# A change to a kernel

A Trainium2 kernel in raw Bass. Each change is traced through the code before it is run; then its result is given, and at the end why.

## The inputs

From the reference program:

~~~python
D_MODEL = 1024
BATCH = 1
SEQ = 256
DEPTH = 2
A_HEADS = 16
A_KV_HEADS = 4
A_HEAD_DIM = 64
A_REP = A_HEADS // A_KV_HEADS
IDX_HEADS = 8
IDX_DIM = 64
IDX_TOPK_MAX = 256
Q_BLOCK = 128
A_Q = A_HEADS * A_HEAD_DIM
A_KV = A_KV_HEADS * A_HEAD_DIM
A_IN = A_Q + 2 * A_KV + IDX_HEADS * IDX_DIM + IDX_DIM + IDX_HEADS
A_SPLITS = (A_Q, A_Q + A_KV, A_Q + 2 * A_KV, A_Q + 2 * A_KV + IDX_HEADS * IDX_DIM,
            A_Q + 2 * A_KV + IDX_HEADS * IDX_DIM + IDX_DIM)
B_HEADS = 4
B_DK = D_MODEL // 2 // B_HEADS
B_DV = D_MODEL // B_HEADS
B_GATE_RANK = 16
B_GATE_TAU = 16.0
B_CHUNK = 64
B_QK = B_HEADS * B_DK
B_V = B_HEADS * B_DV
B_IN = 2 * B_QK + 2 * B_V + B_GATE_RANK
B_SPLITS = (B_QK, 2 * B_QK, 2 * B_QK + B_V, 2 * B_QK + 2 * B_V)
D_FF = 4 * D_MODEL
ROPE_THETA = 500000.0
ROT_DIM = A_HEAD_DIM // 4
LN_EPS = 1e-5
RMS_EPS = 1e-6
DN_ALPHA = (2 * DEPTH) ** 0.25
DN_BETA = (8 * DEPTH) ** -0.25
N_A_LAYERS = (DEPTH + 1) // 2
N_B_LAYERS = DEPTH // 2
DEPTH_2 = 1
def setup_inputs(seed=0):
    out = dict(first_inputs(seed))
    for name, value in second_inputs(seed + 1).items():
        if name != "x":
            out[name + "_2"] = value
    return out
def setup_inputs(seed=0):
    import zlib
    import numpy as np
    out = dict(_drawn_inputs(seed))
    spreads = {}
    factors = {'b_b_a': 4.426,
     'b_g_norm': 8.0,
     'b_fgt_2': 32.856,
     'lam_q1_2': 4.431,
     'lam_k1_2': 3.186,
     'lam_k2_2': 2.822,
     'diff_norm_2': 2.768,
     'b_glu_2': 7.302,
     'conv_dw_b_2': 3.971,
     'conv_ln_g_2': 2.797,
     'conv_ln_b_2': 8.0,
     'b_gate_2': 8.0,
     'ffn_dw_b_2': 3.892}
    for name, (base, spread) in spreads.items():
        noise = np.random.default_rng([zlib.crc32(name.encode()), seed]).standard_normal(out[name].shape)
        drawn = base * np.exp(spread * noise) if base else spread * noise
        out[name] = __import__('jax').numpy.asarray(drawn.astype(out[name].dtype))
    for name, factor in factors.items():
        out[name] = (out[name] * factor).astype(out[name].dtype)
    return out
~~~

## The kernel

This version passes the check below. Parts that the changes do not touch are left out, as marked.

~~~python
import numpy as np
import concourse.bass as bass
from concourse import mybir
from concourse.alu_op_type import AluOpType as ALU
from contextlib import ExitStack
P = 128
S = 256
D = 1024
DB = D // P
RING = 4
UT = 16
UW = UT * P
AHEAD = 3
# ... lines 14 to 20 left out
FB = 22
# ... lines 22 to 30 left out
UNITS = [("iq", 2), ("k", 1), ("v", 1), ("q", 4), ("ao", 4),
# ... lines 32 to 39 left out
COUNT = dict(UNITS)
U0 = {}
NU = 0
for _name, _n in UNITS:
    U0[_name] = NU
# ... lines 45 to 47 left out
def plan():
    job, last, n = {}, {}, [0]
    def add(name, i=0, unit=None, banks=1):
# ... lines 51 to 57 left out
    def norm(name, mean=False):
        if mean:
            add(name + "_mean")
        add(name + "_sq"); add(name + "_rstd")
# ... lines 62 to 116 left out
JOB, LAST = plan()
# ... lines 118 to 156 left out
def build(nc, units_d, x_d, mem_d, pos_d, vec_d, const_d, narrow_a_d, narrow_b_d, narrow_f_d, w_a2_d, b_fgt_d, lam_d, out_d):
# ... lines 158 to 161 left out
    with ctx:
        def sem(name):
            return ctx.enter_context(nc.semaphore(name))
        def sbuf(name, shape, dt=f32, where=ctx):
            return where.enter_context(nc.sbuf_tensor(name, shape, dt))
        raw = [sbuf(f"raw{i}", [P, UW]) for i in range(RING)]
        whi = [sbuf(f"whi{i}", [P, UW], f32r) for i in range(RING)]
        wlo = [sbuf(f"wlo{i}", [P, UW], f32r) for i in range(RING)]
        h = sbuf("h", [P, DB, S])
        z = sbuf("z", [P, DB, S])
# ... lines 172 to 184 stand in the diff
        def vcol(name, i=0):
            return vec[:, COL[name] + i:COL[name] + i + 1]
        ident, ones = const("ident"), const("ones", 0, P)
        lg = [sbuf(f"lg{i}", [P, 2, S]) for i in range(2)]
        pr = [sbuf(f"pr{i}", [P, 2, S]) for i in range(2)]
        pT = [sbuf(f"pT{i}", [P, 4, P]) for i in range(2)]
        nmax = sbuf("nmax", [P, 2, 2])
        rsum = sbuf("rsum", [P, 2, 2])
        rinv = sbuf("rinv", [P, 2])
        squares_of = pr + lg
        shsq = pT[0][0:1, 0:2, :].rearrange("p a s -> p (a s)")
        def stage(*tensors):
            with ExitStack() as own:
                return [sbuf(t[0], t[1], t[2] if len(t) > 2 else f32, own) for t in tensors]
# ... lines 199 to 236 left out
        lin = [ctx.enter_context(nc.psum_tensor(f"lin{i}", [P, 2, S], f32)) for i in range(RING)]
# ... lines 238 to 242 left out
        job_done = sem("job_done")
        evac = [sem(f"evac{i}") for i in range(RING)]
# ... lines 245 to 257 left out
        z_summed, centered, squared, normed = sem("z_summed"), sem("centered"), sem("squared"), sem("normed")
        shifted, near_squared, near_added, shift_squared = sem("shifted"), sem("near_squared"), sem("near_added"), sem("shift_squared")
        paired, scaled, inv_ready = sem("paired"), sem("scaled"), sem("inv_ready")
# ... lines 261 to 272 left out
        def counts(events):
            n, out = 0, {}
            for name, k in events:
                out[name] = n
                n += k
# ... lines 278 to 290 stand in the diff
        SUMMED = {ln: 8 * i for ln, i in LN.items()}
        NEAR = counts([("ln0", 5), ("ln1", 6), ("ln2", 5), ("ln3", 6)])
        ADDED = {ln: 5 * i for ln, i in LN.items()}
        def per(n, g, step):
            return n if g is None else n + g * step
        def low_ready(eng, u, g=None):
            if u in POOL_LOWS:
                eng.wait_ge(pool_lo_ready, u - POOL_LOWS[0] + 1)
            elif u in DMA_LOWS:
# ... lines 300 to 302 left out
        def evacuated(eng, j, g=None):
            eng.wait_ge(evac[j % RING], per(j // RING + 1, g, 1))
        def filled(eng, j, g=None):
            eng.wait_ge(job_done, per(j + 1, g, RING))
# ... lines 307 to 309 left out
            def link(self, ins):
                ins.then_inc(self.sem, 1)
                self.n += 1
                self.eng.wait_ge(self.sem, per(self.n, self.g, self.step))
# ... lines 314 to 322 left out
        UNITS_ATT = [("D", j, t) for j in range(4) for t in range(2)] \
# ... lines 324 to 336 left out
        def att_scores(u, m):
            bank, at = (m, 0) if UNITS_ATT[u][0] == "D" else (u % 2, S * m)
# ... lines 339 to 341 left out
        block = ctx.enter_context(nc.Block())
        @block.sync
        def _(sp):
# ... lines 345 to 362 left out
            for c in range(4):
                sp.wait_ge(normed, NORMED["post_ffn"] + c + 1)
# ... lines 365 to 386 left out
        def _(pe):
            mm = nc.tensor.matmul
            def bank(j, g=None):
                if j >= RING:
                    evacuated(pe, j - RING, g)
                return lin[j % RING]
# ... lines 393 to 400 left out
            def unit_up(u, j, g=None):
# ... lines 402 to 406 left out
                last.then_inc(job_done, 1)
            def unit_first(u, j, event, g=None):
# ... lines 409 to 427 left out
                with_low(3).then_inc(job_done, 1)
            def near_sum(ln):
                pe.wait_ge(z_summed, SUMMED[ln] + 4)
                mm(bank(JOB[ln + "_shift", 0])[:, 0, :], ones, zsum[:], start=True, stop=True).then_inc(job_done, 1)
            def unit_narrow(u, j, ln=None, two_jobs=False):
                arrived(u)
                for m in range(2):
# ... lines 435 to 438 left out
                    if m or two_jobs:
                        last.then_inc(job_done, 1)
# ... lines 441 to 447 left out
            def unit_down(u, j, first, g=None, ln=None):
                arrived(u, g)
                o = bank(j, g)
                for k in range(UT):
                    if ln and k == UT // 2:
                        near_sum(ln)
                    if first is not None and k % 2 == 0:
                        pe.wait_ge(flo, first + k // 2 + 1)
                    last = three(o[:, 0, :], tile(u, k), (fh[:, k, :], fl[:, k, :]), k == 0, k == UT - 1)
                last.then_inc(job_done, 1)
            def unit_tok(u, j):
# ... lines 459 to 464 left out
                last.then_inc(job_done, 1)
            def unit_wide(u, j, a):
                arrived(u)
                for b in range(2):
                    o = bank(j + b)
# ... lines 470 to 472 left out
                    last.then_inc(job_done, 1)
            def ups(name, event=None):
                for i in range(COUNT[name]):
                    if event and i == 0:
                        unit_first(U0[name], JOB[name, 0], event)
                    else:
                        unit_up(U0[name] + i, JOB[name, i])
            def have(event, n=4):
                pe.wait_ge(split_lo, SPLIT[event] + n)
# ... lines 482 to 496 stand in the diff
                    else:
# ... lines 498 to 504 stand in the diff
                for n in range(heads):
                    for t in range(2):
                        col = 2 * (i * heads + n) + t
                        last = mm(o[:, n, t * P:(t + 1) * P], inv[:, col:col + 1].broadcast_to([P, P]), ident, start=True, stop=True)
                last.then_inc(job_done, 1)
            def norm(name, idle=6):
                keep_warm(idle)
                square_sum(name)
                keep_warm(2)
                spread(name)
                keep_warm(11)
            def layer_norm(name):
                keep_warm(5)
                pe.wait_ge(z_summed, SUMMED[name] + DB)
                mm(bank(JOB[name + "_mean", 0])[:, 0, :], ones, zsum[:], start=True, stop=True).then_inc(job_done, 1)
                pe.wait_ge(near_added, ADDED[name] + 5)
                o = bank(JOB[name + "_sq", 0])
                token_sum(o, 0, squares_of[0][:, 0, :], True, False)
                keep_warm(1)
# ... lines 524 to 530 stand in the diff
                keep_warm(8)
            def att_logits(u):
                k, i, t = UNITS_ATT[u]
                if free_after(u, "FX"):
                    pe.wait_ge(neg_ready, free_after(u, "FX"))
                for m in range(2):
                    o = att_scores(u, m)
                    w = att_keys(u, m)
                    q = slice((m if t is None else t) * P, (m if t is None else t) * P + P)
                    if k == "D":
                        r = slice(64 * m, 64 * m + 64)
                        last = mm(o, aqT[r, i, q], akT[r, i, 0:w], start=True, stop=True)
                    else:
                        last = mm(o, xqT[:, i, q], xkT[:, i, :], start=True, stop=True)
                last.then_inc(lg_ready, 1)
            def forget_logits(u):
                pe.wait_ge(neg_ready, u)
                i = UNITS_ATT[u][1]
                for m in range(2):
# ... lines 550 to 554 left out
                    for e in range(2):
                        r, col = slice(64 * e, 64 * e + 8), 64 * e + i + e
# ... lines 557 to 602 left out
            def pair_scores(p):
# ... lines 604 to 606 left out
                for m in range(2):
                    w, q = P * (m + 1), slice(m * P, m * P + P)
                    for e in range(2):
# ... lines 610 to 612 left out
                        if m:
                            last.then_inc(job_done, 1)
# ... lines 615 to 644 left out
            last.then_inc(job_done, 1)
# ... lines 646 to 651 left out
            last.then_inc(job_done, 1)
            def rope(r, raw_jobs, src):
# ... lines 654 to 657 left out
                mm(o[:, 0:n, :], const("perm"), src, start=True, stop=True).then_inc(job_done, 1)
# ... lines 659 to 663 left out
            for i in range(6):
# ... lines 665 to 673 left out
                last.then_inc(job_done, 1)
# ... lines 675 to 716 left out
            pe.wait_ge(normed, NORMED["ln1"] + 4)
# ... lines 718 to 720 left out
            last.then_inc(job_done, 1)
            evacuated(pe, JOB["alow", 0])
            for i in range(2):
# ... lines 724 to 727 left out
                last.then_inc(job_done, 1)
            def level(l):
# ... lines 730 to 738 left out
                last.then_inc(job_done, 1)
            def states():
# ... lines 741 to 744 left out
                for c in range(3):
                    t, r = c // 2, slice(64 * (c % 2), 64 * (c % 2) + 64)
                    for i in range(2):
# ... lines 748 to 751 left out
                        last.then_inc(state_psum if c else job_done, 1)
# ... lines 753 to 782 left out
            for i in range(4):
                if i == 3:
                    pe.wait_ge(kd_ready, 1)
                    for t in range(2):
# ... lines 787 to 789 left out
                        last.then_inc(job_done, 1)
# ... lines 791 to 798 left out
                if l == 2:
                    states()
            in_chunks()
            unit_up(U0["gr"] + 3, JOB["gr", 3])
            o = bank(JOB["gla_sq", 0])
# ... lines 804 to 810 stand in the diff
                spread("gla", i, 2)
            keep_warm(9)
            narrow_units("go", "ln2", "go")
            layer_norm("ln2")
            mlp(1)
            norm("pre_mix")
            ups("aq", "mix")
            pe.wait_ge(mix_loaded, 48)
            o = bank(JOB["fg", 0])
            for k in range(DB):
                last = mm(o[0:8, 0, :], narrow_f[:, k, :], z[:, k, :], start=k == 0, stop=k == DB - 1)
            last.then_inc(job_done, 1)
# ... lines 823 to 839 left out
            att_step(10, ATT0["D"], 16)
            for i in range(1, 4):
                unit_up(U0["gate0"] + i, JOB["gate0", i])
                att_step(10 + i, ATT0["D"], 16)
                if i == 1:
# ... lines 845 to 851 stand in the diff
                    spread("ya", 1, 2)
            def branch(n, b, i):
                if i == 0:
                    pe.wait_ge(b_lo, 2 * n + 2)
                unit_wide(U0[f"br{b}"] + i, JOB[f"br{b}", i], (bhi, blo))
# ... lines 857 to 864 left out
            for i in range(4):
                unit_up(U0["gate1"] + i, JOB["gate1", i])
                if i == 1:
# ... lines 868 to 871 left out
                    last.then_inc(job_done, 1)
# ... lines 873 to 913 left out
            for c in range(2):
                have("xo", c + 1)
                for b in range(2):
                    for m in range(2):
                        for k in (2 * c, 2 * c + 1):
                            last = three(banks[b][:, m, :], tile(U0["xo"], (2 * b + m) * 4 + k), (xh[:, k, :], xl[:, k, :]), m == k == 0, m == 1 and k == 3)
                    if c:
                        last.then_inc(job_done, 1)
            unit_wide(U0["xo"] + 1, JOB["xo", 1], (xh, xl))
            norm("post_x", 0)
            norm("pre_ffn")
            unit_first(U0["fu"], JOB["fu", 0], "ffn")
            unit_up(U0["fu"] + 1, JOB["fu", 1])
            with pe.Fori(0, (FB - 2) // RING) as g:
                for i in range(2, 2 + RING):
                    unit_up(U0["fu"] + i, JOB["fu", i], g)
            for n in range(DB * FB):
                i, k = divmod(n, FB)
                if n % UT == 0:
                    arrived(U0["fd"] + n // UT)
                if k == 0:
                    o = bank(JOB["fd", i])
                if i == 0:
                    pe.wait_ge(ff_lo, k + 1)
# ... lines 938 to 944 stand in the diff
            chain = Chain(act, act_step)
            eps_ln, eps_rms, one = const("ln_eps"), const("rms_eps"), const("one")
            def two(t, c):
                return t[:, 2 * c:2 * c + 2, :]
            def high_part(u, g=None, used=None):
                if u >= NU:
                    return
                act.wait_ge(raw_full[u % RING], per(16 * (u // RING + 1), g, 16))
                if u >= RING:
                    act.wait_ge(job_done, per(LAST[u - RING] + 1 if used is None else used, g, RING))
                if u in DMA_LOWS:
                    f(wlo[u % RING][:], raw[u % RING][:], ACT.Copy, scale=-1.0).then_inc(negated, 1)
                f(whi[u % RING][:], raw[u % RING][:], ACT.Copy).then_inc(hi_ready, 1)
            def unit(name, i):
                high_part(U0[name] + i + AHEAD)
                filled(act, JOB[name, i])
            def passed(name):
                for i in range(COUNT[name]):
                    high_part(U0[name] + i + AHEAD)
            def copy(name, i, dst, scale=1.0):
                unit(name, i)
                j = JOB[name, i]
                f(dst, lin[j % RING][:], ACT.Copy, scale=scale).then_inc(evac[j % RING], 1)
            def split(event, src, ready, n=4):
                for c in range(n):
                    ready(c)
                    f(two(xh, c), two(src, c), ACT.Copy).then_inc(split_hi, 1)
            def squares(name, src, ready, n=4, bias=None):
                for c in range(n):
                    ready(c)
                    if bias is None:
                        last = f(squares_of[c][:], two(src, c), ACT.Square)
                    else:
                        for m in range(2):
# ... lines 979 to 991 stand in the diff
                return lambda c: act.wait_ge(normed, NORMED[name] + c + 1)
            def is_centered(name, n=4):
                return lambda c: act.wait_ge(centered, CENTERED[name] + c + 1) if c < n - 1 else evacuated(act, JOB[name + "_mean", 0])
            def near_squares(name, ready, blocks):
                ready()
                c, m = blocks[0] // 2, blocks[0] % 2
                f(squares_of[c][:, m:m + len(blocks), :], z[:, blocks[0]:blocks[0] + len(blocks), :], ACT.Square).then_inc(near_squared, 1)
            def is_shifted(name, c):
                return lambda: act.wait_ge(shifted, 4 * LN[name] + 3 + c)
            def layer_norm(name, event, bias):
                j = JOB[name + "_mean", 0]
                filled(act, j)
                f(shsq, lin[j % RING][0:1, 0, :], ACT.Square, scale=D ** -0.5).then_inc(shift_squared, 1)
# ... lines 1005 to 1020 left out
            def att_transposed(u):
# ... lines 1022 to 1025 left out
                f(pT[u % 2][:, 0:n, :], att[2][:, 0:n * P].rearrange("p (n q) -> p n q", q=P), ACT.Copy).then_inc(pT_sb, 1)
            def att_result(u):
# ... lines 1028 to 1032 left out
                f(att_out(u), att[3][:, 0:n * P], ACT.Copy).then_inc(o_done, 2 if k == "F" else 1)
# ... lines 1034 to 1047 left out
            f(iwT[64:72, :], lin[j % RING][64:72, 0, :], ACT.Copy).then_inc(iw_rows, 1)
            for r in (0, 64):
                last = f(ikT[r:r + 64, 0, :], lin[j % RING][0:64, 0, :], ACT.Copy)
            last.then_inc(evac[j % RING], 1)
# ... lines 1052 to 1060 left out
            f(iw[:], lin[j % RING][:, :, 0:8], ACT.Copy, scale=8 ** -0.5).then_inc(evac[j % RING], 1)
            copy("k", 0, kT[:])
            for i in range(6):
# ... lines 1064 to 1069 left out
                f(rbuf[i % 2][:], lin[j % RING][:].rearrange("p a s -> p (a s)"), ACT.Relu, scale=64 ** -0.5).then_inc(evac[j % RING], 1)
            act.wait_ge(roped, 4)
            f(kswap[0:64, :, :], kT[64:128, :, :], ACT.Copy).then_inc(kswapped, 1)
            f(kswap[64:128, :, :], kT[0:64, :, :], ACT.Copy).then_inc(kswapped, 1)
# ... lines 1074 to 1084 left out
            def pair_transposed(p):
# ... lines 1086 to 1088 left out
                f(apT[2 * (p % 2)][:, 0:3, :], att[0][:, 0:3 * P].rearrange("p (n q) -> p n q", q=P), ACT.Copy).then_inc(a_pT_sb[0], 1)
            def pair_result(p):
                act.wait_ge(a_pv_psum, p + 1)
                f(qT[:, p, :], att[2 + p % 2][:, 0:S], ACT.Copy).then_inc(a_done, 1)
# ... lines 1093 to 1113 left out
            def mlp(layer):
                for half in range(2):
                    up, dn = f"up{layer}{half}", f"dn{layer}{half}"
                    base = 8 * (2 * layer + half)
                    with act.Fori(0, 2) as g:
                        for i in range(RING):
# ... lines 1120 to 1122 left out
                            f(relu[i % 2][:], lin[j % RING][:], ACT.Relu).then_inc(evac[j % RING], 1)
                            act.wait_ge(sqr_done, per(base + i + 1, g, RING))
                            f(fh[:, bass.ds(g * 8 + 2 * i, 2), :], sqr[i % 2][:], ACT.Copy).then_inc(fhi, 1)
# ... lines 1126 to 1149 left out
            f(alow[:], lin[j % RING][0:16, 0, :], ACT.Copy).then_inc(evac[j % RING], 1)
# ... lines 1151 to 1161 left out
            for i in range(2):
                f(two(decay, i), two(decay, i), ACT.Ln, bias=one).then_inc(softplus, 1)
            def gla_fill(name, i):
                unit(name, i)
                f(two(rgate, i), lin[JOB[name, i] % RING][:], ACT.Tanh, scale=0.5).then_inc(gr_tanh, 1)
# ... lines 1167 to 1169 left out
            for i in range(4):
# ... lines 1171 to 1176 left out
                elif i == 2:
                    for t in range(2):
                        j = JOB["kd", t]
                        filled(act, j)
                        f(pr[t][:].rearrange("p a s -> p (a s)"), lin[j % RING][:].rearrange("p a s -> p (a s)"), ACT.Copy).then_inc(evac[j % RING], 1)
            for l in range(6):
                if l < 5:
                    level_decay(l + 1)
                if l == 2:
                    for i in range(2):
                        j = JOB["state", i]
                        filled(act, j)
                        f(state0[i], lin[j % RING][:], ACT.Copy).then_inc(evac[j % RING], 1)
# ... lines 1190 to 1193 left out
            for i in range(2):
                for half in range(2):
                    act.wait_ge(gla_out, 2 * i + half + 1)
                    f(qk[:, 4 * i:4 * i + 4, :].rearrange("p b (t c s) -> p b t c s", t=2, c=2)[:, :, :, half, :],
                      att[2 * half + i][:].rearrange("p (b t s) -> p b t s", t=2, s=64), ACT.Copy).then_inc(gla_read, 1)
            for hd in range(4):
                act.wait_ge(gla_read, 2 if hd < 2 else 4)
                f(two(z, hd), two(qk, hd), ACT.Square).then_inc(gla_squared, 1)
# ... lines 1202 to 1218 left out
            f(fc[0:8, :], fc[0:8, :], ACT.Ln, bias=one[0:8, :]).then_inc(fg_soft, 1)
# ... lines 1220 to 1230 left out
            def branch_split(n, src, ready):
                for c in range(2):
                    ready(c)
                    f(two(bhi, c), two(src, c), ACT.Copy).then_inc(b_hi, 1)
            def gates(b, i):
                unit(f"gate{b}", i)
                j = JOB[f"gate{b}", i]
                for m in range(2):
                    col = b * 8 + 2 * i + m
                    last = f(gate[:, 2 * i + m, :], lin[j % RING][:, m, :], ACT.Tanh, scale=0.5, bias=hvec[:, col:col + 1])
                last.then_inc(evac[j % RING], 1)
            for s in range(10):
                if s < 4:
                    unit("c", s)
                    j = JOB["c", s]
                    if s % 2 == 0:
# ... lines 1247 to 1250 left out
                        last.then_inc(evac[j % RING], 1)
                else:
# ... lines 1253 to 1255 left out
                    if i % 3 == 0:
                        if i:
                            evacuated(act, JOB["s", i - 2])
                        f(mtmp[1][:], lin[j % RING][:], ACT.Copy).then_inc(evac[j % RING], 1)
                    elif i % 3 == 2:
                        f(two(sgate, i // 3), lin[j % RING][:], ACT.Copy).then_inc(evac[j % RING], 1)
# ... lines 1262 to 1265 left out
            for i in range(2):
                f(two(z, i), two(aqT, i), ACT.Square).then_inc(ya_squared, 1)
# ... lines 1268 to 1310 left out
            for i in range(4):
# ... lines 1312 to 1314 left out
                if i == 0:
                    squares("mem", memT, lambda c: act.wait_ge(mem_loaded, 16))
            split("mem", memT, is_scaled("mem"))
            squares("post_mix", z, lambda c: evacuated(act, JOB["out", c]))
            copy("xk", 0, two(xkT, 0))
            deviation("post_mix", D, eps_rms)
            copy("xk", 1, two(xkT, 1))
            copy("xv", 0, xv_tok[:, :, 0:S])
            squares("pre_x", h, is_normed("post_mix"))
            deviation("pre_x", D, eps_rms)
            copy("xv", 1, xv_tok[:, :, S:2 * S])
            split("xq", z, is_scaled("pre_x"))
            copy("xq", 0, two(xqT, 0))
            att_step(0, ATT0["X"], 4)
            copy("xq", 1, two(xqT, 1))
# ... lines 1330 to 1342 stand in the diff
            split("ffn", z, is_scaled("pre_ffn"))
            for s in range(FB + 2):
                if s < FB:
                    u = s
                    unit("fu", u)
# ... lines 1348 to 1350 left out
                    f(fpad[u % 2][:, :, 2:], lin[j % RING][:], ACT.Copy).then_inc(evac[j % RING], 1)
                    evacuated(act, j)
                    for m in range(2):
                        b = FB * m + u
                        last = f(fconv[:, u % 2, m, :], fpad[u % 2][:, m, 0:S], ACT.Identity, scale=vcol("ffn_dw_2", b), bias=vcol("ffn_dw_b_2", b))
                    last.then_inc(ff_tap, 1)
                if 1 <= s < FB + 1:
                    u = s - 1
                    act.wait_ge(ff_conv, u + 1)
                    f(fth[:, u % 2, :], fconv[:, u % 2, 0, :], ACT.Tanh, scale=0.5).then_inc(ff_tanh, 1)
                if s >= 2:
# ... lines 1362 to 1370 stand in the diff
            v = nc.vector
            chain = Chain(dve, dve_step)
            link = chain.link
            def two(t, c):
                return t[:, 2 * c:2 * c + 2, :]
            def over(row, n=2):
                return row[:, None, :].broadcast_to([P, n, S])
            def psum(j, g=None):
                filled(dve, j, g)
                return lin[j % RING]
            def read_out(ins, j):
                ins.then_inc(evac[j % RING], 1)
            def low_part(u, g=None):
                if u < NU and u not in DMA_LOWS:
# ... lines 1385 to 1392 left out
            def inverse(name, n=2):
                for c in PAIRS.get(name, ()):
                    dve.wait_ge(squared, SQUARED[name] + c + 1)
# ... lines 1396 to 1399 left out
            def center(name, t, width, n=4):
                j = JOB[name + "_mean", 0]
                p = psum(j)
                for c in range(n):
                    ins = v.scalar_tensor_tensor(out=two(t, c), in0=over(p[:, 0, :]), scalar=-1.0 / width, in1=two(t, c), op0=ALU.mult, op1=ALU.add)
# ... lines 1405 to 1411 left out
            def scale(name, c, src, dst, g_name, i=0):
                j = JOB[name + "_rstd", 0]
                p = psum(j)
                for m in (2 * c, 2 * c + 1):
                    ins = v.scalar_tensor_tensor(out=dst[:, m, :], in0=src[:, m, :], scalar=vcol(g_name, i + m), in1=p[:, 0, :], op0=ALU.mult, op1=ALU.mult)
                if c < 3:
                    ins.then_inc(scaled, 1)
                else:
                    read_out(ins, j)
            def layer_norm(name, layer, event, g_name, b_name):
                def bias(m):
                    return vcol(b_name, DB * layer + m)
                def low_biased(c):
                    dve.wait_ge(split_hi, SPLIT[event] + c + 1)
                    for m in (2 * c, 2 * c + 1):
                        ins = v.scalar_tensor_tensor(out=xl[:, m, :], in0=z[:, m, :], scalar=bias(m), in1=xh[:, m, :].bitcast(f32), op0=ALU.add, op1=ALU.subtract)
# ... lines 1428 to 1431 left out
                for c in range(4):
                    ins = v.scalar_tensor_tensor(out=two(z, c), in0=over(p[:, 0, :]), scalar=-1.0 / D, in1=two(z, c), op0=ALU.mult, op1=ALU.add)
# ... lines 1434 to 1446 left out
                dve.wait_ge(scaled, SCALED[name] + 3)
                evacuated(dve, JOB[name + "_rstd", 0])
                for m in range(DB):
                    ins = v.tensor_scalar(h[:, m, :], z[:, m, :], bias(m), None, ALU.add)
                    if m % 2:
                        ins.then_inc(normed, 1)
                link(v.memset(zsum[:], 0.0))
                dve.wait_ge(normed, NORMED[name] + 4)
# ... lines 1455 to 1457 left out
                    scale(name, c, src, dst, g_name)
                    if c:
                        low(event, dst, c - 1)
                low(event, dst, 3)
            def rms_residual(name, g_name):
# ... lines 1463 to 1477 stand in the diff
                dve.wait_ge(z_summed, n)
            def near_shift(ln, src, alpha):
                j = JOB[ln + "_shift", 0]
                p = psum(j)
                for n, c in enumerate((2, 3, 0, 1)):
                    v.scalar_tensor_tensor(out=two(z, c), in0=over(p[:, 0, :]), scalar=-2.0 / D / (alpha if c >= 2 else 1.0),
                                           in1=two(src if c >= 2 else z, c), op0=ALU.mult, op1=ALU.add).then_inc(shifted, 1)
                read_out(v.scalar_tensor_tensor(out=zsum[:], in0=p[:, 0, :], scalar=-8.0 / D, in1=zsum[:], op0=ALU.mult, op1=ALU.add), j)
                evacuated(dve, j)
                dve.wait_ge(shifted, 4 * LN[ln] + 4)
            def add_squares(ln, n, squares, a, b):
                dve.wait_ge(near_squared, NEAR[ln] + squares)
# ... lines 1490 to 1584 left out
            for i in range(6):
# ... lines 1586 to 1588 left out
                for n, hd in enumerate(heads):
                    first = i in (0, 2) and n == 0
                    ins = v.scalar_tensor_tensor(out=work[:, t, 0:w], in0=rbuf[i % 2][:, n * w:(n + 1) * w], scalar=iw[:, t, hd:hd + 1],
# ... lines 1592 to 1723 left out
            def level_pairs(l):
# ... lines 1725 to 1730 left out
                for side, src in ((0, gkT), (1, gqT)):
                    part = [t.rearrange("p a (n two w) -> p (a n) two w", two=2, w=half)[:, :, side, :] for t in (qk[:, 4 * (l % 2):4 * (l % 2) + 4, :], src[:], decay[:])]
                    ins = v.tensor_tensor(part[0], part[1], part[2], ALU.mult)
# ... lines 1734 to 1758 left out
            def carry(c):
                for i in range(2):
# ... lines 1761 to 1765 left out
                    for n in range(2):
                        hd = 2 * i + n
                        ins = v.scalar_tensor_tensor(out=state_of(c, hd), in0=state_of(c - 1, hd), scalar=b_exp[:, hd, c * 64 + 63:c * 64 + 64],
# ... lines 1769 to 1788 left out
            def gated(hd):
                dve.wait_ge(gla_read, 2 * (hd // 2) + 2)
                for dv in range(2):
                    m = 2 * hd + dv
                    ins = v.scalar_tensor_tensor(out=rgate[:, m, :], in0=rgate[:, m, :], scalar=vcol("b_g_norm", dv), in1=qk[:, m, :], op0=ALU.mult, op1=ALU.mult)
# ... lines 1794 to 1802 left out
            for hd in range(4):
                j = JOB["gla_rstd", hd // 2]
                p = psum(j)
                if hd % 2:
                    ins = v.scalar_tensor_tensor(out=two(qk, hd), in0=two(rgate, hd), scalar=0.5, in1=over(p[:, 1, :]), op0=ALU.mult, op1=ALU.mult)
                    read_out(ins, j)
                else:
                    ins = v.scalar_tensor_tensor(out=two(qk, hd), in0=two(rgate, hd), scalar=0.5, in1=over(p[:, 0, :]), op0=ALU.mult, op1=ALU.mult)
# ... lines 1811 to 1839 left out
            def conv_taps(n0, n1):
                for n in range(n0, min(n1, 4 * CONV_K)):
# ... lines 1842 to 1847 left out
                    else:
                        ins = v.scalar_tensor_tensor(out=conv[:, b, :], in0=x, scalar=w, in1=conv[:, b, :], op0=ALU.mult, op1=ALU.add)
# ... lines 1850 to 1867 left out
            def branch_sum(n, b, i, event=None):
                for c in (2 * i, 2 * i + 1):
# ... lines 1870 to 1875 left out
                    else:
                        ins = v.scalar_tensor_tensor(out=two(z, c), in0=t[:], scalar=0.5, in1=two(z, c), op0=ALU.mult, op1=ALU.add)
# ... lines 1878 to 1882 left out
            for s in range(10):
                next_low(*(("c", s) if s < 4 else ("s", s - 4)))
                if s < 4 and s % 2:
# ... lines 1886 to 1889 left out
                    for m in range(2):
                        b = s - 1 + m
                        ins = v.scalar_tensor_tensor(out=upad[:, b, CPAD:], in0=p[:, m, :], scalar=vcol("b_glu_2", b), in1=mtmp[0][:, m, :], op0=ALU.add, op1=ALU.mult)
# ... lines 1893 to 1908 left out
            for i in range(1, 4):
# ... lines 1910 to 1913 left out
                elif i == 3:
                    for c in range(2):
                        j = JOB["ya_rstd", c]
                        p = psum(j)
                        for n in range(2):
                            hd = 2 * c + n
                            ins = v.scalar_tensor_tensor(out=aqT[:, hd, :], in0=aqT[:, hd, :], scalar=hvec[:, 40:41], in1=p[:, n, :], op0=ALU.mult, op1=ALU.mult)
# ... lines 1921 to 1949 left out
            for b in range(4):
                ins = v.scalar_tensor_tensor(out=conv[:, b, :], in0=conv[:, b, :], scalar=vcol("conv_ln_g_2", b), in1=p[:, 0, :], op0=ALU.mult, op1=ALU.mult)
# ... lines 1952 to 2003 left out
            for s in range(FB + 2):
                if s < FB:
# ... lines 2006 to 2008 left out
                    for m in range(2):
                        x, acc, b = fpad[u % 2][:, m, :], fconv[:, u % 2, m, :], FB * m + u
                        link(v.scalar_tensor_tensor(out=acc, in0=x[:, 1:1 + S], scalar=vcol("ffn_dw_2", 2 * FB + b), in1=acc, op0=ALU.mult, op1=ALU.add))
                        ins = v.scalar_tensor_tensor(out=acc, in0=x[:, 2:2 + S], scalar=vcol("ffn_dw_2", 4 * FB + b), in1=acc, op0=ALU.mult, op1=ALU.add)
# ... lines 2013 to 2015 left out
                if 1 <= s < FB + 1:
# ... lines 2017 to 2026 left out
            low_part(U0["fd"] + AHEAD)
            for i in range(DB):
                j = JOB["fd", i]
                for u in range(U0["fd"] + RING, NU):
# ... lines 2031 to 2037 stand in the diff
    for pair in blocks:
        cols = np.concatenate([np.arange(c, c + P) for c in pair])
        kb = w.shape[0] // P
        out.append(w[:, cols].reshape(kb, P, len(pair), P).transpose(1, 2, 0, 3).reshape(P, -1))
# ... lines 2042 to 2044 left out
def tiles_tok(w, start, n):
    return [w[:, start + i * S:start + (i + 1) * S].reshape(DB, P, S).transpose(1, 0, 2).reshape(P, -1) for i in range(n)]
# ... lines 2047 to 2074 left out
    g["xo"] = tiles_wide(i["w_xo_2"][0])
    g["fu"] = tiles_up(up, [(P * b, P * (FB + b)) for b in range(FB)])
    g["fd"] = np.split(np.concatenate(tiles_down(dn), 1), COUNT["fd"], 1)
# ... lines 2078 to 2107 left out
~~~

## The check

Each version is built for the chip and then run in the instruction-level simulator with its race detector on. The run must end, and the outputs must be finite and agree with the reference within bounds. A version can fail by a data race, a semaphore race, a deadlock, NaN or inf, wrong values, a read of memory that it has not written, or a refusal by the build. The simulator fills memory that was never written with NaN and refuses most reads of bytes that still belong to an earlier tile.

## Change 1, to the kernel above

~~~diff
--- before.py
+++ after.py
@@ -172,13 +172,14 @@
         sbuf("ahead_of_x", [P, 16])
         xh = sbuf("xh", [P, DB, S], f32r)
         xl = sbuf("xl", [P, DB, S], f32r)
-        sbuf("behind_x", [P, 40])
+        sbuf("behind_x", [P, 32])
         consts = sbuf("consts", [P, NC])
         vec = sbuf("vec", [P, NV])
         hvec = sbuf("hvec", [P, 32 + 8 + 1])
         zsum = sbuf("zsum", [P, S])
         dev = sbuf("dev", [P, 8])
         inv = sbuf("inv", [P, 8])
+        sqrt_ahead = sbuf("sqrt_ahead", [P, 1])
         def const(name, a=0, b=None):
             n = dict(CONSTS)[name]
             return consts[:, CC[name] + a:CC[name] + (n if b is None else b)]
@@ -278,13 +279,13 @@
             return out
         SPLIT = counts([(e, 4) for e in ("x", "ao", "mlp0", "gla", "go", "mlp1", "mix", "out", "mem", "xq")] + [("xo", 2), ("ffn", 4)])
         NORMED = counts([("ln0", 4), ("ln1", 4), ("ln2", 4), ("ln3", 4), ("post_mix", 4), ("post_x", 4), ("post_ffn", 4)])
-        SCALED = counts([(e, 3) for e in ("ln0", "ln1", "ln2", "ln3", "pre_mix", "mem", "pre_x", "pre_ffn")])
+        SCALED = counts([(e, 3) for e in ("ln0", "ln1", "ln2", "ln3", "pre_mix", "mem", "post_mix", "pre_x", "post_x", "pre_ffn", "post_ffn")])
         CENTERED = counts([("conv", 1)])
         LN = {"ln0": 0, "ln1": 1, "ln2": 2, "ln3": 3}
         SQUARED = counts([("pre_mix", 4), ("conv", 2), ("mem", 4),
                           ("post_mix", 4), ("pre_x", 4), ("post_x", 4), ("pre_ffn", 4), ("post_ffn", 4)])
         PAIRS = {"conv": (0, 1), "mem": range(4), "post_mix": range(4),
-                 "post_x": range(4), "post_ffn": range(4)}
+                 }
         PAIRED = counts([(e, len(p)) for e, p in PAIRS.items()])
         INV = counts([(e, 1) for e in ("ln0", "ln1", "gla", "ln2", "ln3", "pre_mix", "ya", "conv", "mem", "post_mix", "pre_x",
                                        "post_x", "pre_ffn", "post_ffn")])
@@ -482,15 +483,16 @@
             def keep_warm(n):
                 for _ in range(n):
                     mm(att[0][:, 0:P], ident, ident, start=True, stop=True)
-            def token_sum(o, col, block, first, last, width=P):
+            def token_sum(o, col, block, first, last, width=8):
                 flat = o[:].rearrange("p a s -> p (a s)")
                 for t in range(2):
                     ins = mm(flat[:, (col + t) * width:(col + t + 1) * width], block[:, t * P:(t + 1) * P], ones[:, 0:width],
                              start=first and t == 0, stop=last and t == 1)
                 return ins
-            def square_sum(name, blocks=DB):
-                o = bank(JOB[name + "_sq", 0])
-                for c in range(blocks // 2):
+            def square_sum(name, blocks=DB, chunks=None):
+                chunks = range(blocks // 2) if chunks is None else chunks
+                o = bank(JOB[name + "_sq", 0]) if 0 in chunks else lin[JOB[name + "_sq", 0] % RING]
+                for c in chunks:
                     added = c in PAIRS.get(name, ())
                     if added:
                         pe.wait_ge(paired, PAIRED[name] + PAIRS[name].index(c) + 1)
@@ -498,7 +500,8 @@
                         pe.wait_ge(squared, SQUARED[name] + c + 1)
                     for n in range(1 if added else 2):
                         last = token_sum(o, 0, squares_of[c][:, n, :], c == n == 0, c == blocks // 2 - 1 and (added or n == 1))
-                last.then_inc(job_done, 1)
+                if blocks // 2 - 1 in chunks:
+                    last.then_inc(job_done, 1)
             def spread(name, i=0, heads=1):
                 pe.wait_ge(inv_ready, INV[name] + 1)
                 o = bank(JOB[name + "_rstd", i])
@@ -524,7 +527,7 @@
                 pe.wait_ge(shift_squared, LN[name] + 1)
                 flat = o[:].rearrange("p a s -> p (a s)")
                 for t in range(2):
-                    last = mm(flat[:, t * P:t * P + 8], shsq[:, t * P:(t + 1) * P], const("neg")[0:1, :], start=False, stop=t == 1)
+                    last = mm(flat[:, t * 8:t * 8 + 8], shsq[:, t * P:(t + 1) * P], const("neg")[0:1, :], start=False, stop=t == 1)
                 last.then_inc(job_done, 1)
                 keep_warm(2)
                 spread(name)
@@ -804,7 +807,7 @@
             for hd in range(4):
                 pe.wait_ge(gla_squared, hd + 1)
                 for b in range(2):
-                    last = token_sum(o, 2 * hd, z[:, 2 * hd + b, :], hd == b == 0, hd == 3 and b == 1, 64)
+                    last = token_sum(o, 2 * hd, z[:, 2 * hd + b, :], hd == b == 0, hd == 3 and b == 1)
             last.then_inc(job_done, 1)
             keep_warm(3)
             for i in range(2):
@@ -845,7 +848,7 @@
                     pe.wait_ge(ya_squared, 2)
                     o = bank(JOB["ya_sq", 0])
                     for hd in range(4):
-                        last = token_sum(o, 2 * hd, z[:, hd, :], hd == 0, hd == 3, 64)
+                        last = token_sum(o, 2 * hd, z[:, hd, :], hd == 0, hd == 3)
                     last.then_inc(job_done, 1)
                 elif i == 2:
                     spread("ya", 0, 2)
@@ -938,7 +941,12 @@
                 last = three(o[:, 0, :], tile(U0["fd"] + n // UT, n % UT), (gh[:, k, :], gl[:, k, :]), k == 0, k == FB - 1)
                 if k == FB - 1:
                     last.then_inc(job_done, 1)
-            norm("post_ffn", 0)
+                if k == FB // 2 and i in (5, 7):
+                    square_sum("post_ffn", chunks=[0, 1] if i == 5 else [2])
+            square_sum("post_ffn", chunks=[3])
+            keep_warm(2)
+            spread("post_ffn")
+            keep_warm(11)
         @block.scalar
         def _(act):
             f = nc.scalar.activation
@@ -979,13 +987,14 @@
                             last = f(squares_of[c][:, m, :], src[:, 2 * c + m, :], ACT.Square, bias=bias(2 * c + m))
                     last.then_inc(squared, 1)
             def deviation(name, over, eps, n=2):
-                width = P if n == 2 else 64
                 j = JOB[name + "_sq", 0]
                 filled(act, j)
                 if INV[name]:
                     act.wait_ge(inv_ready, INV[name])
-                sums = lin[j % RING][:].rearrange("p a s -> p (a s)")[:, 0:n * width].rearrange("p (n w) -> p n w", w=width)[:, :, 0]
+                sums = lin[j % RING][:].rearrange("p a s -> p (a s)")[:, 0:n * 8].rearrange("p (n w) -> p n w", w=8)[:, :, 0]
                 f(dev[:, 0:n], sums, ACT.Sqrt, scale=1.0 / over, bias=eps).then_inc(evac[j % RING], 1)
+            def load_sqrt():
+                f(sqrt_ahead[:], const("one"), ACT.Sqrt)
             def is_scaled(name):
                 return lambda c: act.wait_ge(scaled, SCALED[name] + c + 1) if c < 3 else evacuated(act, JOB[name + "_rstd", 0])
             def is_normed(name):
@@ -1330,13 +1339,15 @@
             for s in range(1, 4 + 3):
                 att_step(s, ATT0["X"], 4)
             split("xo", xqT, lambda c: act.wait_ge(o_done, ATT0["X"] + 2 * c + 2), 2)
-            passed("xo")
+            high_part(U0["xo"] + AHEAD)
             for c in range(4):
                 j = JOB["xo", 0] + c
+                if c == 2:
+                    high_part(U0["xo"] + 1 + AHEAD)
+                    load_sqrt()
                 filled(act, j)
+                f(squares_of[c][:], lin[j % RING][:], ACT.Square).then_inc(squared, 1)
                 f(two(z, c), lin[j % RING][:], ACT.Copy).then_inc(evac[j % RING], 1)
-                evacuated(act, j)
-                f(squares_of[c][:], two(z, c), ACT.Square).then_inc(squared, 1)
             deviation("post_x", D, eps_rms)
             squares("pre_ffn", h, is_normed("post_x"))
             deviation("pre_ffn", D, eps_rms)
@@ -1362,9 +1373,18 @@
                     u = s - 2
                     act.wait_ge(ff_y, u + 1)
                     f(gh[:, u, :], fy[:, u % 2, :], ACT.Copy).then_inc(ff_hi, 1)
-            for i in range(COUNT["fd"]):
-                high_part(U0["fd"] + i + AHEAD)
-            squares("post_ffn", z, lambda c: evacuated(act, JOB["fd", 2 * c + 1]))
+            load_sqrt()
+            high_part(U0["fd"] + AHEAD)
+            for i in range(DB):
+                j = JOB["fd", i]
+                filled(act, j)
+                for u in range(U0["fd"] + RING, NU):
+                    if LAST[u - RING] == j:
+                        high_part(u)
+                last = f(squares_of[i // 2][:, i % 2, :], lin[j % RING][:, 0, :], ACT.Square)
+                if i % 2:
+                    last.then_inc(squared, 1)
+                f(z[:, i, :], lin[j % RING][:, 0, :], ACT.Copy).then_inc(evac[j % RING], 1)
             deviation("post_ffn", D, eps_rms)
         @block.vector
         def _(dve):
@@ -1463,15 +1483,20 @@
                 inverse(name)
                 j = JOB[name + "_rstd", 0]
                 p = psum(j)
+                def add_pair(c):
+                    dve.wait_ge(scaled, SCALED[name] + c + 1)
+                    v.tensor_tensor(two(h, c), two(h, c), two(z, c), ALU.add).then_inc(normed, 1)
                 for c in range(4):
                     for m in (2 * c, 2 * c + 1):
                         ins = v.scalar_tensor_tensor(out=z[:, m, :], in0=z[:, m, :], scalar=vcol(g_name, m), in1=p[:, 0, :], op0=ALU.mult, op1=ALU.mult)
-                        if m == DB - 1:
-                            read_out(ins, j)
-                            evacuated(dve, j)
-                        elif m % 2:
-                            link(ins)
-                    v.tensor_tensor(two(h, c), two(h, c), two(z, c), ALU.add).then_inc(normed, 1)
+                    if c < 3:
+                        ins.then_inc(scaled, 1)
+                    else:
+                        read_out(ins, j)
+                    if c:
+                        add_pair(c - 1)
+                evacuated(dve, j)
+                v.tensor_tensor(two(h, 3), two(h, 3), two(z, 3), ALU.add).then_inc(normed, 1)
                 dve.wait_ge(normed, NORMED[name] + 4)
             def add_up(m, n):
                 v.tensor_tensor(zsum[:, None, :], zsum[:, None, :], z[:, m:m + 1, :], ALU.add).then_inc(z_summed, 1)
@@ -2031,7 +2056,6 @@
                     if LAST[u - RING] == j:
                         filled(dve, j)
                         low_part(u)
-                read_out(v.tensor_copy(z[:, i, :], psum(j)[:, 0, :]), j)
             rms_residual("post_ffn", "norm_ffn_post_2")
 def tiles_up(w, blocks):
     out = []
~~~

### Trace

1. The hunks in order:
- `behind_x` shrinks from 40 to 32 columns; `sqrt_ahead` [P,1] is new.
- `SCALED` gains post_mix, post_x and post_ffn; `PAIRS` loses post_x and post_ffn.
- `token_sum` width becomes 8; `square_sum` takes `chunks`.
- The `neg` columns move to `t * 8`; the gla and ya sums drop width 64.
- The post_ffn square sum is cut into pieces inside the fd loop.
- `deviation` reads stride 8; `load_sqrt` is added.
- The xo evacuation squares straight from PSUM; its second `high_part` moves to c == 2.
- ScalarE takes over the fd evacuation, and the VectorE copy goes.
- `rms_residual` replaces `link` with `scaled` and adds one block pair late.

2. Space: 8 columns of 4 bytes free 32 bytes per partition, and `sqrt_ahead` takes 4. Its only writer is ScalarE, and nothing reads it. Its source `const("one")` already serves as the [P,1] bias `one`. No growth arises.

3. Sums of width 8. For col 0, t = 0 writes columns 0..7 and t = 1 writes 8..15; `start=first and t == 0` is set once. Does the second range lose data or add to stale data? The Trainium skill's PSUM page says the first flagged matmul clears bits over the whole 2 KiB bank and quadrants, and a later unflagged matmul overwrites where bits are clear, then adds. `lin` is [P,2,256] fp32, exactly 2 KiB. Columns 8..15 are therefore overwritten once and then accumulated. The `neg` correction lands on `t * 8:t * 8 + 8`, the same columns. For eight head sums, hd = 3, t = 1 gives index 7, columns 56..63. `deviation` reads `0:n * 8` at offset 0 of each 8: columns 0 and 8 for n = 2, and 0..56 by 8 for n = 8. All are written. Left-out callers pass no visible width.

4. `SCALED`. The printed order on ScalarE is mem, post_mix, pre_x, post_x, pre_ffn, post_ffn, matching the new list. Each entry adds 3, and `rms_residual` increments for c = 0, 1, 2 only. With base b for post_mix, pre_x starts at b + 3, and its users read `SCALED[name]`. All increments come from VectorE, so values are reached in one order.

5. `rms_residual` by hand. c = 0 writes z blocks 0 and 1, the second incrementing `scaled` to b + 1. c = 1 gives b + 2, then `add_pair(0)` waits for b + 1 and reads z 0..1. c = 2 gives b + 3, then `add_pair(1)` waits for b + 2. c = 3 increments evac through `read_out`; `add_pair(2)` waits for b + 3; `evacuated(dve, j)` precedes the last add. Every read of z sits behind the increment of the write it needs. Block 2c lacks its own increment, but the Trainium skill gives VectorE a strict FIFO and the increment stands on the later instruction. `normed` still rises four times, in block order.

6. Pairs removed. For post_x, `PAIRS.get` returns the empty tuple, so `square_sum` waits on `SQUARED + c + 1` and sums n = 0 and 1. VectorE's `inverse` loop has no trips. `PAIRED` for conv, mem and post_mix is unchanged, as the removed names came last. No `paired` increment is left expected.

7. xo evacuation. `high_part(U0["xo"] + 1 + AHEAD)` fills the slot of unit U0["xo"], whose LAST is xo job 1. At c == 2 ScalarE has already passed jobs 0 and 1. Could the delay starve VectorE or PE? The old order waited for job 1 before any evacuation, so nothing needed for jobs 0 and 1 hung on this part. Jobs 2 and 3 use unit U0["xo"] + 1, prepared earlier. Square and Copy both read PSUM after `filled`; evac is on the Copy, behind the Square in ScalarE's FIFO, so the bank is not handed back early. The dropped `evacuated` served a read of z that no longer exists.

8. Does post_x or post_ffn read z before the last Copy lands, given that `squared` now fires first? `deviation` follows that Copy on ScalarE and increments the sq bank's evac; spread and rstd come after it. VectorE scales z only after `psum` of rstd, whose job follows `inv_ready`. The exact wait of `inverse` on `dev` is in left-out lines, but `dev` is the reciprocal's input. The chain covers z.

9. fd loop banks. Number the fd jobs 0..7 with banks 0..3 twice; sq is job 8, bank 0, and rstd is job 9, bank 1. The job table itself is partly left out; this order follows the use order that `job_done` needs. At i = 5, k = 11, `bank(8)` waits for fd 4's evacuation. The open accumulation of fd 5 is in bank 1, with fd 6 and 7 in 2 and 3. Does the sq `start` erase one of them? Its zero region is bank 0 only. Chunk 2 at i = 7 uses `lin` directly without a start flag, as does chunk 3. `job_done` for sq comes only with chunk 3, after fd 7's increment, so the counter order holds.

10. Cycle check. Chunks 0 and 1 need squares of fd 0..3, and the bank needs fd 4's copy, all requiring jobs complete by i = 5. Chunk 2 needs fd 4 and 5, complete by i = 7. Weight units: 176 tiles make 11 units; units 0..6 end in jobs 0,1,2,2,3,4,5, so parts 4..10 are made after those jobs. PE needs unit 4 at tile 64 (job 2), unit 7 at 112 (job 5), unit 8 at 128 (job 5), unit 9 at 144 (job 6), and unit 10 at 160 (job 7). Each need is later than its release. VectorE's low parts keep `filled` and follow the same order. `high_part(U0["fd"] + AHEAD)` covers unit 3. None is omitted or doubled.

11. Buffers of the fd evacuation. ScalarE writes z after fd 0; VectorE's earlier low split of z fed the fu products that precede fd. `squares_of` was last read by PE for pre_ffn, before ff work. `squared` rises at odd i, four times. The two `load_sqrt` writes to `sqrt_ahead` are on one in-order engine, with many waits between them.

12. Weighing: the riskiest new access is the sq accumulation opened in bank 0 during fd 5, closed by `evacuated(pe, j - RING, g)` inside `bank` and by ScalarE placing evac on the Copy after the Square. Next is the late z add, closed by `dve.wait_ge(scaled, SCALED[name] + c + 1)`. No fault was found in the printed lines; the left-out parts of `inverse` and `plan` leave some doubt. The forecast is a pass.

Verdict before the run: it passes the check (chance of passing: 87 in 100).

### Result

The version passed the check.

## Why change 1 passed

A near version deadlocked:

~~~text
DeadlockException: Deadlock detected!
simulate(): machine quiescent with 6 timeline(s) still parked — deadlock:
  Core 0: PE waits for ACT, ACT waits for PE.
  The program has branches, so an instruction said to be still to come may never run.
  Core 0: PE is stuck at I-8916 (EventSemaphore, just before kernel.py:489): evac0 (Sem113) is 67 and must be >= 69. ACT I-11126 (Activation, kernel.py:1385) would add 1, but comes 8 instructions after I-11116, where ACT is stuck; 2 more instructions would add to it.
[cut]
~~~

From that version to this one:

~~~diff
--- before.py
+++ after.py
@@ -173,5 +173,5 @@
         xh = sbuf("xh", [P, DB, S], f32r)
         xl = sbuf("xl", [P, DB, S], f32r)
-        sbuf("behind_x", [P, 40])
+        sbuf("behind_x", [P, 32])
         consts = sbuf("consts", [P, NC])
         vec = sbuf("vec", [P, NV])
@@ -942,6 +942,6 @@
                 if k == FB - 1:
                     last.then_inc(job_done, 1)
-                if k == FB // 2 and i in (3, 5, 7):
-                    square_sum("post_ffn", chunks=[(i - 3) // 2])
+                if k == FB // 2 and i in (5, 7):
+                    square_sum("post_ffn", chunks=[0, 1] if i == 5 else [2])
             square_sum("post_ffn", chunks=[3])
             keep_warm(2)
@@ -1374,10 +1374,12 @@
                     act.wait_ge(ff_y, u + 1)
                     f(gh[:, u, :], fy[:, u % 2, :], ACT.Copy).then_inc(ff_hi, 1)
-            for i in range(COUNT["fd"]):
-                high_part(U0["fd"] + i + AHEAD)
             load_sqrt()
+            high_part(U0["fd"] + AHEAD)
             for i in range(DB):
                 j = JOB["fd", i]
                 filled(act, j)
+                for u in range(U0["fd"] + RING, NU):
+                    if LAST[u - RING] == j:
+                        high_part(u)
                 last = f(squares_of[i // 2][:, i % 2, :], lin[j % RING][:, 0, :], ACT.Square)
                 if i % 2:
~~~

The version holds where the post_ffn square sum opens its bank inside the fd loop, and where ScalarE now both prepares weight units and evacuates fd. By `bank`, opening the sq job (bank 0, after eight fd jobs) needs fd 4 evacuated. The rule is the code's: an engine must not wait for something only its own later instruction can bring.

Two lines keep it. `if k == FB // 2 and i in (5, 7):` opens the bank after fd 4 is issued. In the ScalarE loop, `if LAST[u - RING] == j:` makes each `high_part` wait only for a job already filled, with the Copy to z following.

The near version opened the bank at i = 3 and ran every `high_part` before any evacuation. Its message fits: evac0 is 67 and must be 69, so fd 0 and fd 4 are both missing. A wait for fd 4's own bank would ask for 68. ScalarE was likely stuck in `high_part` for fd unit 8, which reuses unit 4's slot and so waits for fd 3, the job PE was inside.

Either half alone would still deadlock (not run). In the starting kernel the early `high_part` loop was harmless, since VectorE evacuated fd with `read_out(v.tensor_copy(`.

On a chip. No chip run of this version is shown, and a pass in the simulator leaves that open.

The trace in hindsight. The forecast was right. Steps 9 and 10 decided it: step 9 found that the bank opened at i = 5 needs fd 4's evacuation, and step 10 found that units 0 to 6 end in jobs 0, 1, 2, 2, 3, 4, 5, each release preceding its need. Recounted, both hold, and the near message's 67 against 69 agrees with the bank numbering. Steps 7 and 9 rested on the left-out job table in `plan`, and step 8 on left-out waits in `inverse`; the pass settles these for the simulator only.

To carry over. When an evacuation moves to an engine that also prepares weight slots, and a PSUM bank is opened early inside a loop, list what each wait needs and check that the waiting engine issues none of it later.
